# A change to a kernel

A Trainium2 kernel in raw Bass. Each change is traced through the code before it is run; then its result is given, and at the end why.

## The inputs

From the reference program:

~~~python
D_MODEL = 1024
BATCH = 1
SEQ = 512
DEPTH = 1
N_META = 16
CHUNK = 128
ROPE_BASE = 10000.0
EPS = 1e-6
MLA_HEADS = 8
MLA_Q_LORA = 384
MLA_KV_LORA = 256
MLA_NOPE = 64
MLA_ROPE = 32
MLA_V = 64
MLA_QK = MLA_NOPE + MLA_ROPE
RET_HEADS = 8
RET_DK = 64
RET_DV = 128
PEER_HEADS = 8
PEER_NKEYS = 128
PEER_EXPERTS = PEER_NKEYS * PEER_NKEYS
PEER_DQ = 128
PEER_TOPK = 16
PEER_BLOCK = 256
IN_SIZES = (MLA_Q_LORA, MLA_KV_LORA, MLA_ROPE, RET_HEADS * RET_DK, RET_HEADS * RET_DK,
            RET_HEADS * RET_DV, RET_HEADS * RET_DV, D_MODEL, D_MODEL)
IN_WIDTH = sum(IN_SIZES)
GLA_HEADS = 4
GLA_DK = 64
GLA_DV = 128
GLA_GATE_RANK = 16
GLA_GATE_TAU = 16.0
GLA_CHUNK = 64
GLA_QK = GLA_HEADS * GLA_DK
GLA_V = GLA_HEADS * GLA_DV
ATTN_HEADS = 8
ATTN_HEAD_DIM = 64
ATTN_DIM = ATTN_HEADS * ATTN_HEAD_DIM
DILATED_PAIRS = ((128, 1), (512, 4), (2048, 16))
ATTN_BLOCK = 128
MIX_WIDTH = GLA_V + ATTN_DIM
IN_WIDTH_2 = sum(IN_SPLITS)
D_FF = 2816
CONV_WIDTH = 3
N_MOD = 6
def setup_inputs(seed=0):
    out = dict(first_inputs(seed))
    for name, value in second_inputs(seed + 1).items():
        if name != "x":
            out[name + "_2"] = value
    return out
def setup_inputs(seed=0):
    import zlib
    import numpy as np
    out = dict(_drawn_inputs(seed))
    spreads = {}
    factors = {'g_q_lora': 7.537,
     'g_kv_lora': 6.575,
     'g_qk_q': 7.953,
     'g_qk_k': 7.256,
     'g_ret_gn': 3.468,
     'norm1_g_2': 8.0,
     'gla_b_gate_2': 8.0,
     'gla_norm_g_2': 8.0,
     'q_norm_g_2': 8.0,
     'k_norm_g_2': 8.0,
     'norm2_g_2': 8.0,
     'conv_b_2': 8.0}
    for name, (base, spread) in spreads.items():
        noise = np.random.default_rng([zlib.crc32(name.encode()), seed]).standard_normal(out[name].shape)
        drawn = base * np.exp(spread * noise) if base else spread * noise
        out[name] = __import__('jax').numpy.asarray(drawn.astype(out[name].dtype))
    for name, factor in factors.items():
        out[name] = (out[name] * factor).astype(out[name].dtype)
    return out
~~~

## The kernel

This version passes the check below. Parts that the changes do not touch are left out, as marked.

~~~python
from contextlib import ExitStack
import numpy as np
import concourse.bass as bass
from concourse import mybir
from concourse.alu_op_type import AluOpType as ALU
ACT = mybir.ActivationFunctionType
AX = mybir.AxisListType
F32 = mybir.dt.float32
F32R = mybir.dt.float32r
U32 = mybir.dt.uint32
P = 128
D = 1024
KD = D // P
# ... lines 14 to 19 left out
BANK = 512
# ... lines 21 to 23 left out
PEER_H, NKEYS, TOPK = 8, 128, 16
PICKS = PEER_H * TOPK
HALF = SEQ // 2
# ... lines 27 to 29 left out
NF = DFF // P
# ... lines 31 to 55 left out
    mult = (delta <= 128).astype(int) + (delta % 4 == 0) + (delta % 16 == 0)
# ... lines 57 to 212 left out
def project(nc, name, hs, jobs):
    RAW, CUT, AHEAD = 8, 8, 3
    with Phase(nc, name) as ph:
# ... lines 216 to 245 left out
        def _(pe):
            for u, (i, k) in enumerate(units):
# ... lines 248 to 251 left out
                for j, dst in enumerate(outs[i]):
# ... lines 253 to 255 left out
                    first, last = k == 0, k == KD - 1
                    if out[0] == "tok":
                        rows, col, _ = dst
                        bank = acc[0:rows, o % 8, 0:n]
                        pe.matmul(bank, hs[:, 0, k, col:col + rows], hi[:, 0:n], start=first, stop=False)
                        pe.matmul(bank, hs[:, 0, k, col:col + rows], lo[:, 0:n], start=False, stop=False)
                        ins = pe.matmul(bank, hs[:, 1, k, col:col + rows], hi[:, 0:n], start=False, stop=last)
                    else:
                        c = slice(j * P, min((j + 1) * P, n))
                        bank = acc[0:c.stop - c.start, o % 8, :]
                        pe.matmul(bank, hi[:, c], hs[:, 0, k, 0:SEQ], start=first, stop=False)
                        pe.matmul(bank, hi[:, c], hs[:, 1, k, 0:SEQ], start=False, stop=False)
                        ins = pe.matmul(bank, lo[:, c], hs[:, 0, k, 0:SEQ], start=False, stop=last)
                    if last:
# ... lines 270 to 307 left out
def out_project(nc, name, actT, w_dram, kchunks, resid, gate=None, out_dram=None):
    R = 2
    steps = kchunks // R
    with Phase(nc, name) as ph:
# ... lines 312 to 321 left out
        def _(sp):
            def load(r, i):
                sp.dma_start(raw[:, r, :], w_dram[bass.ds((i * R + r) * P, P), :]).then_inc(landed[r], 16)
            for r in range(R):
                load(r, 0)
            with sp.Fori(1, steps) as i:
# ... lines 328 to 336 left out
        def _(act):
            def split(r, i, first=False):
                act.wait_ge(landed[r], (i + 1) * 16)
                if not first:
                    act.wait_ge(used, (i - 1) * R + r + 1)
                act.activation(acut[:, r, 0:1, :], actT[:, bass.ds(i * R + r, 1), :], ACT.Copy)
                act.activation(wcut[:, r, 0, :], raw[:, r, :], ACT.Copy).then_inc(hi_made, 1)
            for r in range(R):
                split(r, 0, first=True)
            with act.Fori(1, steps) as i:
# ... lines 347 to 349 left out
        def _(pe):
            def chunk(r, i, first=False, last=False):
                pe.wait_ge(lo_made, i * R + r + 1)
                for t in range(NT):
                    rows = slice(t * P, (t + 1) * P)
                    for h in range(2):
                        cols = slice(h * BANK, (h + 1) * BANK)
                        bank = acc[:, 2 * t + h, :]
                        pe.matmul(bank, acut[:, r, 0, rows], wcut[:, r, 0, cols], start=first, stop=False)
                        pe.matmul(bank, acut[:, r, 0, rows], wcut[:, r, 1, cols], start=False, stop=False)
                        ins = pe.matmul(bank, acut[:, r, 1, rows], wcut[:, r, 0, cols], start=False, stop=last)
                        if last:
                            ins.then_inc(done, 1)
                if not last:
                    ins.then_inc(used, 1)
            for r in range(R):
                chunk(r, 0, first=(r == 0))
            with pe.Fori(1, steps - 1) as i:
                for r in range(R):
                    chunk(r, i)
            for r in range(R):
                chunk(r, steps - 1, last=(r == R - 1))
        @block.vector
        def _(dve):
            with dve.Fori(0, steps) as i:
                for r in range(R):
                    dve.wait_ge(hi_made, i * R + r + 1)
                    dve.tensor_tensor(acut[:, r, 1:2, :], actT[:, bass.ds(i * R + r, 1), :], acut[:, r, 0:1, :].bitcast(F32), ALU.subtract)
# ... lines 378 to 388 left out
def attention(nc, name, consts, qT, kT, v, vmeta, table_dram, meta, scale, oT):
# ... lines 390 to 393 left out
    with Phase(nc, name) as ph:
# ... lines 395 to 402 left out
        S = ph.ps("S", [P, 2, 2 * BANK])
# ... lines 404 to 415 left out
        def _(pe):
            def score(u):
                h, n = units[u]
                L = meta + (n + 1) * P
# ... lines 420 to 422 left out
                first = min(L, BANK)
                ins = pe.matmul(S[:, u % 2, 0:first], q, kT(h)[:, 0:first], start=True, stop=True)
# ... lines 425 to 462 left out
        def _(dve):
            def bias(u):
                h, n = units[u]
                L = meta + (n + 1) * P
# ... lines 467 to 472 left out
            def norm(u):
                h, n = units[u]
                L = meta + (n + 1) * P
# ... lines 476 to 493 left out
        def _(act):
            def expo(u):
                h, n = units[u]
                L = meta + (n + 1) * P
# ... lines 498 to 542 left out
        S = ph.ps("S", [P, 3, BANK])
# ... lines 544 to 900 left out
def peer_up(nc, consts, half, xs, wq_dram, u_dram, keys_dram, iota_dram, act_buf, picksT):
    ident = consts["ident"]
    C, KU = 2, KD // 2
    R = 2 * C
    Q = PEER_H // C
    steps = Q + NKEYS // C
# ... lines 907 to 916 left out
    with Phase(nc, f"up{half}") as ph:
# ... lines 918 to 942 left out
        S = ph.ps("S", [P, 4, BANK])
# ... lines 944 to 954 left out
        def _(sp):
            def load(r, i, src):
                ks = slice(KU * (r % 2), KU * (r % 2) + KU)
                sp.dma_start(raw[:, r], src[bass.ds(i * C + r // 2, 1), :, ks].rearrange("o p k e -> (o p) k e")).then_inc(landed[r], 16)
# ... lines 959 to 966 left out
            for lo, hi, pool in ((Q, POOL + 1, True), (POOL + 1, steps, False)):
                with sp.Fori(lo, hi) as i:
# ... lines 969 to 972 left out
        def _(act):
            def split(r, i, first=False):
                act.wait_ge(landed[r], (i + 1) * 16)
                if not first:
# ... lines 977 to 981 left out
            def gelu(b, c):
                act.wait_ge(used, 2 * (c + H) + 2)
                act.activation(act_buf[:, bass.ds(c, 1), :], acc[:, b:b + 1, 0:HALF], ACT.Gelu).then_inc(out, 1)
# ... lines 985 to 1001 left out
            def store(t):
                act.wait_ge(turned, t + 1)
                ins = act.activation(picksT[:, :, t * P:(t + 1) * P], T[:, 0:3 * P].rearrange("p (j t) -> p j t", j=3), ACT.Copy)
                ins.then_inc(stored, 1)
            for r in range(R):
                split(r, 0, first=True)
# ... lines 1008 to 1018 left out
            last = Q + 1
            for at, serve, t in sorted([(COPY[t], copy_scores, t) for t in range(TILES)] + [(EXP[t], exponent, t) for t in range(TILES)] +
                                       [(STORE[t], store, t) for t in range(TILES)], key=lambda x: x[0]):
                with act.Fori(last, at + 1) as i:
                    step(i)
                serve(t)
                last = at + 1
            with act.Fori(last, steps) as i:
# ... lines 1027 to 1029 left out
        def _(pool):
            with pool.Fori(0, POOL) as i:
# ... lines 1032 to 1035 left out
        def _(dve):
# ... lines 1037 to 1091 left out
            with dve.Fori(POOL, steps) as i:
# ... lines 1093 to 1096 left out
        def _(pe):
            def unit(r, i, pool, first=False):
                wait_lo(pe, i, r, pool)
                if r % 2 == 0 and not first:
# ... lines 1101 to 1120 left out
                pe.wait_ge(picked, t + 1)
                if t >= 1:
                    pe.wait_ge(stored, t)
                for i in range(3):
                    ins = pe.transpose(T[:, i * P:(i + 1) * P], picks[:, i, :], ident[:])
                ins.then_inc(turned, 1)
            for r in range(R):
                unit(r, 0, True, first=True)
            last = 1
            for at, serve, t in sorted([(SCORE[t], score, t) for t in range(TILES)] + [(TURN[t], turn, t) for t in range(TILES)], key=lambda x: x[0]):
                with pe.Fori(last, at + 1) as i:
                    for r in range(R):
                        unit(r, i, True)
                serve(t)
                last = at + 1
            for lo, hi, pool in ((last, POOL, True), (POOL, steps, False)):
                with pe.Fori(lo, hi) as i:
                    for r in range(R):
                        unit(r, i, pool)
def peer_gate(nc, half, iota_dram, picksT, act_buf):
    G = 4
    steps = HALF // (2 * G)
    e2T, e1T, gateT = (picksT[:, j, :] for j in range(3))
    with Phase(nc, f"gate{half}") as ph:
        scalars = ph.sb("scalars", [P, 2, 2, G // 2])
        iota = ph.sb("iota", [P, P])
        minus = ph.sb("minus", [P, HALF])
        square = ph.sb("square", [P, 2, G // 2, P])
        hot1 = ph.sb("hot1", [P, 2, G, P])
        hot2 = ph.sb("hot2", [P, 2, G, P])
        acc = ph.ps("acc", [P, 2, BANK])
        names = ("loaded", "negated", "squared", "built_dve", "built_act", "fetched", "built_pool", "done", "out")
        loaded, negated, squared, built_dve, built_act, fetched, built_pool, done, out = (ph.sem(n) for n in names)
        block = ph.block()
        @block.sync
        def _(sp):
            sp.dma_start(iota[:], iota_dram).then_inc(loaded, 16)
        @block.vector
        def _(dve):
            def hots(r, i):
                t = (i * 2 + r) * G
                dve.tensor_tensor(hot2[:, r], bc(iota[:], 1, G), bc(e2T[:, bass.ds(t, G)], 2, P), ALU.is_equal).then_inc(built_dve, 1)
            def weigh(r, i):
                a = act_buf[:, :, bass.ds((i * 2 + r) * G, G)]
                dve.tensor_tensor(a, acc[:, r, :].rearrange("p (g e) -> p e g", g=G), a, ALU.mult).then_inc(out, 1)
            dve.tensor_scalar(minus[:], gateT[:], -1.0, None, ALU.mult).then_inc(negated, 1)
            dve.wait_ge(loaded, 16)
            hots(0, 0)
            with dve.Fori(0, steps - 1) as i:
                hots(1, i)
                dve.wait_ge(done, 2 * i + 1)
                weigh(0, i)
                hots(0, i + 1)
                dve.wait_ge(done, 2 * i + 2)
                weigh(1, i)
            hots(1, steps - 1)
            dve.wait_ge(done, 2 * steps - 1)
            weigh(0, steps - 1)
            dve.wait_ge(done, 2 * steps)
            weigh(1, steps - 1)
        @block.scalar
        def _(act):
            def hots(r, i, first=False):
                if not first:
                    act.wait_ge(done, 2 * i + r - 1)
                for g in range(G // 2):
                    t = (i * 2 + r) * G + G // 2 + g
                    ins = act.activation(square[:, r, g, :], iota[:], ACT.Square, bias=e1T[:, bass.ds(t, 1)], scale=-1.0)
                ins.then_inc(squared, 1)
                act.wait_ge(squared, 2 * i + r + 1)
                for g in range(G // 2):
                    t = (i * 2 + r) * G + G // 2 + g
                    ins = act.activation(hot1[:, r, G // 2 + g, :], square[:, r, g, :], ACT.Relu, bias=gateT[:, bass.ds(t, 1)], scale=minus[:, bass.ds(t, 1)])
                ins.then_inc(built_act, 1)
            act.wait_ge(loaded, 16)
            act.wait_ge(negated, 1)
            hots(0, 0, first=True)
            hots(1, 0, first=True)
            with act.Fori(1, steps) as i:
                hots(0, i)
# ... lines 1201 to 1221 stand in the diff
                n = 2 * i + r + 1
                pe.wait_ge(built_dve, n)
                pe.wait_ge(built_act, n)
                pe.wait_ge(built_pool, n)
                for g in range(G):
                    ins = pe.matmul(acc[:, r, g * P:(g + 1) * P], hot1[:, r, g, :], hot2[:, r, g, :], start=True, stop=True)
                ins.then_inc(done, 1)
            products(0, 0)
            products(1, 0)
            with pe.Fori(1, steps) as i:
                for r in range(2):
                    pe.wait_ge(out, 2 * i + r - 1)
                    products(r, i)
def peer_down(nc, half, v_dram, act_buf, resid, c_dram, w_dram, mod):
    C = 2
    R = 2 * C
    steps = NKEYS // C
    SUMS = 3 * KD
    with Phase(nc, f"down{half}") as ph:
        raw = ph.sb("raw", [P, R, BANK])
        vcut = ph.sb("vcut", [P, R, 2, BANK], F32R)
        acut = ph.sb("acut", [P, C, 2, HALF], F32R)
        cond = ph.sb("cond", [P, D])
        ada = ph.sb("ada", [P, D])
        junk = ph.sb("junk", [P, D])
        total = ph.sb("total", [P, 1])
        Y = ph.ps("Y", [P, 4, BANK])
        landed = [ph.sem(f"landed{r}") for r in range(R)]
        names = ("hi_made", "lo_made", "used", "added", "c_loaded", "c_active", "ada_loaded", "summed", "noted")
        hi_made, lo_made, used, added, c_loaded, c_active, ada_loaded, summed, noted = (ph.sem(n) for n in names)
        block = ph.block()
        @block.sync
        def _(sp):
            def load(r, i):
                h = r % 2
                sp.dma_start(raw[:, r:r + 1, :], v_dram[:, bass.ds(i * C + r // 2, 1), h * BANK:(h + 1) * BANK]).then_inc(landed[r], 16)
            def step(i):
                for r in range(R):
                    sp.wait_ge(lo_made, (i - 1) * R + r + 1)
                    load(r, i)
            for r in range(R):
                load(r, 0)
            sp.dma_start(cond[:], c_dram.partition_broadcast(P)).then_inc(c_loaded, 16)
            sp.dma_start(ada[:], w_dram[half * SUMS * P:(half * SUMS + 1) * P, :]).then_inc(ada_loaded, 16)
            step(1)
            with sp.Fori(1, SUMS) as j:
                step(2 * j)
                sp.wait_ge(summed, j)
                sp.dma_start(ada[:], w_dram[bass.ds((half * SUMS + j) * P, P), :]).then_inc(ada_loaded, 16)
                step(2 * j + 1)
            with sp.Fori(2 * SUMS, steps) as i:
                step(i)
        @block.scalar
        def _(act):
            def split(r, i, first=False):
                b = r // 2
                if r % 2 == 0:
                    if not first:
                        act.wait_ge(used, (i - 1) * R + r + 2)
                    act.activation(acut[:, b, 0:1, :], act_buf[:, bass.ds(i * C + b, 1), :], ACT.Copy)
                act.wait_ge(landed[r], (i + 1) * 16)
                act.activation(vcut[:, r, 0, :], raw[:, r, :], ACT.Copy).then_inc(hi_made, 1)
            for r in range(R):
                split(r, 0, first=True)
            act.wait_ge(c_loaded, 16)
            act.activation(cond[:], cond[:], ACT.Silu).then_inc(c_active, 1)
            with act.Fori(1, steps) as i:
                for r in range(R):
                    split(r, i)
        @block.vector
        def _(dve):
            def step(i):
                for r in range(R):
                    b = r // 2
                    dve.wait_ge(hi_made, i * R + r + 1)
                    if r % 2 == 0:
                        dve.tensor_tensor(acut[:, b, 1:2, :], act_buf[:, bass.ds(i * C + b, 1), :], acut[:, b, 0:1, :].bitcast(F32), ALU.subtract)
                    dve.tensor_tensor(vcut[:, r, 1, :], raw[:, r, :], vcut[:, r, 0, :].bitcast(F32), ALU.subtract).then_inc(lo_made, 1)
            step(0)
            dve.wait_ge(c_active, 1)
            with dve.Fori(0, SUMS) as j:
# ... lines 1303 to 1307 left out
                dve.tensor_copy(mod[:, bass.ds(half * SUMS + j, 1)], total[:]).then_inc(noted, 1)
                dve.wait_ge(noted, j + 1)
            with dve.Fori(2 * SUMS + 1, steps) as i:
# ... lines 1311 to 1317 left out
        def _(pe):
            def unit(r, i, first=False, last=False):
                h, b = r % 2, r // 2
                pe.wait_ge(lo_made, i * R + r + 1)
                for t in range(2):
                    bank, rows = Y[:, 2 * t + h, :], slice(t * P, (t + 1) * P)
                    pe.matmul(bank, acut[:, b, 0, rows], vcut[:, r, 0, :], start=first, stop=False)
                    pe.matmul(bank, acut[:, b, 0, rows], vcut[:, r, 1, :], start=False, stop=False)
                    ins = pe.matmul(bank, acut[:, b, 1, rows], vcut[:, r, 0, :], start=False, stop=last)
                ins.then_inc(used, 1)
            for r in range(R):
                unit(r, 0, first=(r < 2))
            with pe.Fori(1, steps - 1) as i:
                for r in range(R):
                    unit(r, i)
            for r in range(R):
                unit(r, steps - 1, last=(r >= 2))
def peer(nc, consts, resid, mod, d):
    for half in range(2):
        with Phase(nc, f"peer{half}") as ph:
            picksT = ph.sb("picksT", [P, 3, HALF])
            with Phase(nc, f"experts{half}") as ph2:
# ... lines 1340 to 1342 left out
                peer_up(nc, consts, half, xs, d["w_peer_q"], d["peer_u"], d["peer_keys"], d["c_iota"], act_buf, picksT)
                peer_gate(nc, half, d["c_iota"], picksT, act_buf)
# ... lines 1345 to 1479 left out
def gla(nc, consts, qkT, v, lowT, grT, d, mixT):
    ident = consts["ident"]
    H, C = GLA_H, GLA_CHUNK
# ... lines 1483 to 1508 left out
        S = ph.ps("S", [P, 2, BANK])
# ... lines 1510 to 1678 left out
def ffn_up(nc, hs, w_dram, cw_dram, cb_dram, gT):
    R = 2
    steps = NF // R
    with Phase(nc, "ffn") as ph:
# ... lines 1683 to 1694 left out
        def _(sp):
            def load(r, i):
                sp.dma_start(raw[:, r], w_dram[bass.ds(i * R + r, 1)].rearrange("o p g k n -> (o p) g k n")).then_inc(landed[r], 16)
# ... lines 1698 to 1701 left out
            with sp.Fori(1, steps) as i:
# ... lines 1703 to 1706 left out
        def _(pe):
# ... lines 1708 to 1718 left out
            with pe.Fori(1, steps) as i:
# ... lines 1720 to 1723 left out
        def _(act):
            def split(r, i, first=False):
                act.wait_ge(landed[r], (i + 1) * 16)
                if not first:
                    act.wait_ge(done, (i - 1) * R + r + 1)
                act.activation(cut[:, r, 0], raw[:, r], ACT.Copy).then_inc(hi_made, 1)
            def chunk(r, i, first=False):
                c = i * R + r
                if not first:
                    act.wait_ge(out, c - R + 1)
                act.wait_ge(done, c + 1)
                for g in range(2):
                    ins = act.activation(u[:, r, g, :], acc[:, 2 * r + g, :], ACT.Identity, bias=cb[:, bass.ds(c * 2 + g, 1)],
                                         scale=cw[:, bass.ds(c * 6 + g * 3 + 2, 1)])
# ... lines 1738 to 1740 left out
            split(0, 0, first=True)
            split(1, 0, first=True)
            act.wait_ge(loaded, 32)
            for r in range(R):
                split(r, 1)
                chunk(r, 0, first=True)
            with act.Fori(1, steps - 1) as i:
# ... lines 1748 to 1750 left out
            for r in range(R):
                chunk(r, steps - 1)
        @block.vector
        def _(dve):
# ... lines 1755 to 1757 left out
            def chunk(r, i):
                c = i * R + r
                dve.wait_ge(biased, c + 1)
                for j, s in ((1, tap1), (0, conved)):
                    lag = 2 - j
                    for g in range(2):
                        ins = dve.scalar_tensor_tensor(u[:, r, g, lag:], acc[:, 2 * r + g, 0:SEQ - lag], cw[:, bass.ds(c * 6 + g * 3 + j, 1)],
# ... lines 1765 to 1770 left out
                dve.tensor_tensor(gT[:, bass.ds(c, 1), :], sl[:, r:r + 1, :], u[:, r, 1:2, :], ALU.mult).then_inc(out, 1)
# ... lines 1772 to 1774 left out
            with dve.Fori(0, steps - 1) as i:
# ... lines 1776 to 1778 left out
            for r in range(R):
                chunk(r, steps - 1)
# ... lines 1781 to 1886 left out
~~~

## The check

Each version is built for the chip and then run in the instruction-level simulator with its race detector on. The run must end, and the outputs must be finite and agree with the reference within bounds. A version can fail by a data race, a semaphore race, a deadlock, NaN or inf, wrong values, a read of memory that it has not written, or a refusal by the build. The simulator fills memory that was never written with NaN and refuses most reads of bytes that still belong to an earlier tile.

## Change 1, to the kernel above

~~~diff
--- before.py
+++ after.py
@@ -1201,21 +1201,26 @@
                 hots(1, i)
         @block.gpsimd
         def _(pool):
-            def hots(r, i, first=False):
+            def fetch(r, i):
+                pool.tensor_copy(scalars[:, r], picksT[:, 1:3, bass.ds((i * 2 + r) * G, G // 2)]).then_inc(fetched, 1)
+            def hots(r, i, first=False, last=False):
                 if not first:
                     pool.wait_ge(done, 2 * i + r - 1)
-                t = (i * 2 + r) * G
-                pool.tensor_copy(scalars[:, r], picksT[:, 1:3, bass.ds(t, G // 2)]).then_inc(fetched, 1)
                 pool.wait_ge(fetched, 2 * i + r + 1)
+                if not last:
+                    fetch(1 - r, i + r)
                 for g in range(G // 2):
                     ins = pool.tensor_scalar(hot1[:, r, g, :], iota[:], scalars[:, r, 0, g:g + 1], scalars[:, r, 1, g:g + 1], ALU.is_equal, ALU.mult)
                 ins.then_inc(built_pool, 1)
             pool.wait_ge(loaded, 16)
+            fetch(0, 0)
             hots(0, 0, first=True)
             hots(1, 0, first=True)
-            with pool.Fori(1, steps) as i:
+            with pool.Fori(1, steps - 1) as i:
                 hots(0, i)
                 hots(1, i)
+            hots(0, steps - 1)
+            hots(1, steps - 1, last=True)
         @block.tensor
         def _(pe):
             def products(r, i):
~~~

### Trace

1. The diff has one hunk, all in the `gpsimd` body of `peer_gate`.
   - New `fetch(r, i)`: copies `picksT[:, 1:3, ...]` into `scalars[:, r]` and increments `fetched`.
   - `hots` loses its own copy. After its wait on `fetched` it calls `fetch(1 - r, i + r)` unless `last`.
   - A prologue `fetch(0, 0)` is added.
   - The loop becomes `Fori(1, steps - 1)`, with `hots(0, steps - 1)` and `hots(1, steps - 1, last=True)` after it.
   - Touched: `scalars` [P, 2, 2, 2], `picksT` reads, `hot1[:, r, 0:2]`, and semaphores `fetched`, `built_pool` and `done`. No allocation changes.

2. Indices. HALF = 256 and G = 4, so `steps = HALF // (2 * G)` is 32. `hots(0, i)` fetches (1, i), and `hots(1, i)` fetches (0, i+1).
   - (0,0) reads column 0.
   - (1,0) reads column 4.
   - (0,1) reads column 8.
   - (1,31) reads column 63*4 = 252, two columns wide, so it ends at 254 of 256.

   `hots(1, 31)` fetches nothing because of `last=True`. There are 64 fetches for 64 uses, and each use finds its own tokens in slot r.

3. Does `fetched` count correctly? The fetch for (r, i) is number 2i+r+1.
   - Prologue: 1 issued.
   - `hots(0,0)` waits for 1, then issues number 2.
   - `hots(1,0)` waits for 2, then issues number 3.
   - At i = 15, `hots(0,15)` waits for 31 and issues 32; `hots(1,15)` waits for 32 and issues 33.
   - At the end, `hots(0,31)` waits for 63 and issues 64; `hots(1,31)` waits for 64.

   At each wait only the needed number of increments has been issued. No different increment can meet the wait, so it closes the read-after-write from copy to `tensor_scalar` as well.

4. Deadlock? `hots(0,1)` waits for `done` 1, which comes from `products(0,0)`. That needs `built_pool` 1 from `hots(0,0)`, which has no `done` wait. `hots(1,31)` waits for `done` 62, from `products(1,30)`, which needs `built_pool` 62. That is issued two calls earlier, in `hots(1,30)`. `built_pool` totals 64, the same as PE's last wait of n = 64. There is no cycle.

5. Operands. The copy has the same shapes as before: a source of [P, 2, 2] and a destination `scalars[:, r]` of [P, 2, 2], both in SBUF. Only SBUF is touched, so GpSimd may do it. Is `picksT` written before the early `fetch(0, 0)`? It is filled by ACT's `store` in the previous phase. The old first copy likewise preceded every wait except `loaded`, and that wait still stands before `fetch(0, 0)`. `loaded` itself says nothing about `picksT`. What orders it is the end of the `up` phase, in the unprinted `Phase`. The change leaves that relation as it was.

6. `hot1[:, r, 0:2]` is overwritten only after `pool.wait_ge(done, 2 * i + r - 1)`. For (0,1) that is `done` 1, from `products(0,0)`, the last reader. For (1,1) it is 2. This write-after-read keeps its semaphore.

7. Now slot reuse in `scalars`. What orders a fetch into slot s after the last readers of slot s? In the old code the copy for (0,1) stood after `done` >= 1. That came from PE after `built_pool` >= 1, so the old readers had completed. In the new code the Pool stream is:
   - `fetch(0,0)`, wait `fetched` 1, `fetch(1,0)`
   - two `tensor_scalar` reading `scalars[:, 0]`, the second incrementing `built_pool` to 1
   - wait `fetched` 2, `fetch(0,1)` writing `scalars[:, 0]`

   The wait for 2 is met by `fetch(1,0)`, which was issued before the two readers. It says nothing about their completion. `hots(1,0)` has `first=True`, so it has no `done` wait either.

8. Does a middle trip repair this? In `hots(1,15)` the wait is `done` >= 30, from `products(1,14)`. The readers of `scalars[:, 0]` are those of `hots(0,15)`, whose completion is `built_pool` 31 and is only implied by `done` 31. Then `fetch(0,16)` writes the slot. It is one short.

   In `hots(0,16)` the wait is `done` >= 31, from `products(0,15)`. `fetch(1,16)` overwrites slot 1, read by `hots(1,15)`, whose completion is `built_pool` 32. Again it is one short. Every fetch from (0,1) on, 62 of them, writes a slot whose readers have no completed semaphore in front of the write.

9. Can queue order stand in for the missing edge? The Trainium skill's GPSIMD reference says that each Q7 core starts instruction N+1 when its own share of N is finished, and that nothing else holds the next instruction back. Readers and writer here use the same partitions, so the same core does both. On silicon a core would finish reading its scalars before overwriting them, so values are likely right.

   No semaphore completion edge exists, however, and the race detector judges recorded ordering. The passing kernel gives a hint. In `peer_down`, DVE runs `tensor_copy(mod..., total[:]).then_inc(noted, 1)` followed by `dve.wait_ge(noted, j + 1)`. In the printed lines that wait serves only to finish the read of `total` before the same engine writes it again. That is the same kind of hazard. It is a hint, not proof, since the lines that write `total` are left out.

10. Remaining places. The last fetch (1,31) overwrites slot 1 after `done` 61 while its readers belong to `hots(1,30)`, number 62: the same pattern. The tail `hots(1,31)` reads slot 1 after `fetched` 64, which is sound. ACT's `hot1` slices 2 and 3 are disjoint from Pool's.

11. Weighing. Indices, counts and liveness hold, and finite correct values are expected. The one weakness is the write of `scalars[:, 0]` by `fetch(0,1)` against the reads by `hots(0,0)`, ordered by Pool queue position alone. It would be met in the first trip, on any schedule, if the detector asks for a completion edge within one engine. If the detector accepts in-order execution for a write after a read, the version passes. The forecast leans to a reported data race on `scalars`, with a pass as the real alternative.

Verdict before the run: it fails with a data race (chance of passing: 40 in 100).

### Result

The version failed with a data race.

~~~text
RaceCondition: Single-core race (core 0)
WRITE(gate0_scalars) without proper synchronization with prior op READ(gate0_scalars) which is Pool instruction #197, but this WRITE is only synchronized with Pool instructions through #195.
Prior Instruction I-7315 :  PL TensorScalarPtr out=[dt.float32@gate0_hot1_set:[[1024, 128], [1, 128]]] in=[dt.float32@gate0_iota_set:[[128, 128], [1, 128]], dt.float32@gate0_scalars_set:[[8, 128], [1, 1]], dt.float32@gate0_scalars_set+2:[[8, 128], [1, 1]]] op0=AluOpType.is_equal reverse0=False op1=AluOpType.mult reverse1=False apply_transpose=False is_tensor_scalar_addr=False is_scalar_tensor_tensor=False is_tensor_tensor_scan=False negate_second_output=False 
Current Instruction I-7318 :  PL TensorCopy wait:S[gate0_fetched]>=2 out=[dt.float32@gate0_scalars_set:[[8, 128], [1, 4]]] in=[dt.float32@peer0_picksT_set+264:[[768, 128], [256, 2], [1, 2]]]  update:S[gate0_fetched]++1
~~~

## Trying a fix

Step 7 found it: `picksT_set+264` is column 8, so I-7318 is `fetch(0, 1)`, and I-7315 is the `g = 0` reader in `hots(0, 0)`. `fetched` >= 2 does not cover #197. Each early fetch needs `built_pool` >= 2i+r; `done` would add a needless wait on PE.

~~~diff
--- before.py
+++ after.py
@@ -1209,4 +1209,6 @@
                 pool.wait_ge(fetched, 2 * i + r + 1)
                 if not last:
+                    if r or not first:
+                        pool.wait_ge(built_pool, 2 * i + r)
                     fetch(1 - r, i + r)
                 for g in range(G // 2):
~~~

Before `fetch(0, 1)` the wait is for `built_pool` 1, after `hots(0, 0)`; before `fetch(1, 31)` it is for 62, after `hots(1, 30)`. Each count belongs to the preceding call, so nothing deadlocks, and later increments follow the wait in Pool order. The increment sits on the second reader; PE already relies on it to cover both `hot1` writes. A second fault hidden behind this race is the remaining risk, and a small one. Chance of passing: 93 in 100.

The patched version passed the check.

The run confirms that the `built_pool` wait clears the race and hides no second fault from the check; the patched version was not run on a chip. The patch adds a real completion edge, one call back, which is what the check asks for; for the reason given below, a chip did not need it. It gives up the overlap of the early copy, and of what follows it on Pool, with the preceding call's `tensor_scalar` instructions; the copy still stands ahead of its own call's readers. The printed lines show no other place to mend.

## Why change 1 failed

The deciding rule comes from the message: for this check, a write after a read on Pool needs the read's completion, shown by a semaphore wait or an explicit drain, in front of the write, and queue position is not enough. Before the change, the copy stood behind `done` >= 2i+r-1, and PE reaches that count only after `built_pool` 2i+r-1, the last readers of the same slot.

On a chip, the operands share start partition 0, so one Q7 core handles both, and the Trainium skill's GPSIMD page says a core starts N+1 after its share of N. By that page only the checker objects (not run).

The trace in hindsight. Step 7 decided it, and steps 8 and 10 carry it through the later trips. Recounted: 64 fetches of which 62 reuse a slot, `done` 30 against `built_pool` 31, 31 against 32, and 61 against 62; all hold. Step 9 guessed at the detector's rule from `peer_down`, where the lines that write `total` are left out; the result settles that Pool queue position alone does not order a write after a read for this check. Step 5 rested on the unprinted `Phase`; the patched version keeps that early `fetch(0, 0)` and passes.

To carry over. When a copy into a two-slot buffer is moved one call ahead on the same Pool queue, recount whether a wait before it covers the completion of that slot's last readers; a `done` wait that sufficed for the old position can be one short.
